# A change to a kernel

A Trainium2 kernel in Tile. Each change is traced through the code before it is run; then its result is given, and at the end why.

## The inputs

From the reference program:

~~~python
D_MODEL = 1024
BATCH = 1
SEQ = 512
DEPTH = 2
N_MIXERS = 2
N_HEADS = 16
HEAD_DIM = D_MODEL // N_HEADS
Q_BLOCK = 128
SSM_GROUP = 16
N_GROUPS = D_MODEL // SSM_GROUP
STATE = 64
D_FF = ((8 * D_MODEL // 3 + 127) // 128) * 128
CONV_W = 3
N_ATTN = (DEPTH + 1) // 2
N_SSM = DEPTH // 2
EPS = 1e-6
DT_MIN = 1e-3
DT_MAX = 1e-1
kernel_name = "hybrid_stickbreak_s5_convffn_adaln"
_drawn_inputs = setup_inputs
def setup_inputs(seed: int = 0) -> dict:
    key = jax.random.key(seed)
    ks = iter(jax.random.split(key, 40))
    nrm = lambda shape, std: jax.random.normal(next(ks), shape, jnp.float32) * std
    D, G, P, H, F = D_MODEL, N_GROUPS, STATE, SSM_GROUP, D_FF
    n_idx = jnp.arange(P, dtype=jnp.float32)
    inp = {}
    inp["x"] = nrm((BATCH, SEQ, D), 1.0)
    inp["c"] = nrm((BATCH, D), 1.0)
    inp["norm_mix"] = 1.0 + nrm((DEPTH, D), 0.02)
    inp["norm_ffn"] = 1.0 + nrm((DEPTH, D), 0.02)
    inp["w_mod"] = nrm((DEPTH, D, 6 * D), 0.5 * D ** -0.5)
    inp["b_mod"] = nrm((DEPTH, 6 * D), 0.02)
    inp["w_qkv"] = nrm((N_ATTN, D, 3 * D), D ** -0.5)
    inp["w_o_attn"] = nrm((N_ATTN, D, D), D ** -0.5)
    inp["w_in_ssm"] = nrm((N_SSM, D, D), D ** -0.5)
    inp["a_re"] = -0.5 + nrm((N_SSM, G, P), 0.01)
    inp["a_im"] = math.pi * n_idx + nrm((N_SSM, G, P), 0.01)
    inp["log_dt"] = jax.random.uniform(next(ks), (N_SSM, G), jnp.float32,
                                       math.log(DT_MIN), math.log(DT_MAX))
    inp["b_re"] = nrm((N_SSM, G, P, H), (2 * H) ** -0.5)
    inp["b_im"] = nrm((N_SSM, G, P, H), (2 * H) ** -0.5)
    inp["c_re"] = nrm((N_SSM, G, H, P), (2 * P) ** -0.5 * 4.0)
    inp["c_im"] = nrm((N_SSM, G, H, P), (2 * P) ** -0.5 * 4.0)
    inp["d_skip"] = nrm((N_SSM, D), 1.0)
    inp["w_glu"] = nrm((N_SSM, D, D), D ** -0.5)
    inp["b_glu"] = nrm((N_SSM, D), 0.02)
    inp["w_o_ssm"] = nrm((N_SSM, D, D), D ** -0.5)
    inp["w_up"] = nrm((DEPTH, D, 2 * F), D ** -0.5)
    inp["conv_w"] = nrm((DEPTH, CONV_W, 2 * F), CONV_W ** -0.5)
    inp["conv_b"] = nrm((DEPTH, 2 * F), 0.02)
    inp["w_down"] = nrm((DEPTH, F, D), F ** -0.5)
    inp["norm_out"] = 1.0 + nrm((D,), 0.02)
    inp["w_fin"] = nrm((D, 2 * D), 0.5 * D ** -0.5)
    inp["b_fin"] = nrm((2 * D,), 0.02)
    return inp
def setup_inputs(seed=0):
    import zlib
    import numpy as np
    out = dict(_drawn_inputs(seed))
    spreads = {}
    factors = {'norm_mix': 8.0,
     'norm_ffn': 7.087,
     'a_re': 64.0,
     'b_im': 2.688,
     'c_im': 2.677,
     'b_glu': 64.0,
     'conv_b': 7.45,
     'norm_out': 8.333,
     'b_re': 2.978,
     'c_re': 2.949,
     'b_fin': 2.902}
    for name, (base, spread) in spreads.items():
        noise = np.random.default_rng([zlib.crc32(name.encode()), seed]).standard_normal(out[name].shape)
        drawn = base * np.exp(spread * noise) if base else spread * noise
        out[name] = __import__('jax').numpy.asarray(drawn.astype(out[name].dtype))
    for name, factor in factors.items():
        out[name] = (out[name] * factor).astype(out[name].dtype)
    return out
~~~

## The kernel

This version passes the check below. Parts that the changes do not touch are left out, as marked.

~~~python
import math
from contextlib import ExitStack, contextmanager
import concourse.bass as bass
import concourse.tile as tile
from concourse import mybir
F32 = mybir.dt.float32
F32R = mybir.dt.float32r
BF16 = mybir.dt.bfloat16
I32 = mybir.dt.int32
AF = mybir.ActivationFunctionType
ALU = mybir.AluOpType
PSUM = bass.MemoryType.PSUM
DRAM = bass.MemoryType.DRAM
P = 128
T = 512
D = 1024
KD = D // P
F = 2816
NF = F // P
NH = 16
HD = 64
NG = 64
NPAIR = NG // 2
GROUPS = (8, 8, 6)
CH = 8
NC = T // CH
EPS = 1e-6
# ... lines 28 to 40 stand in the diff
APIN = 7
FILL = (4, 7, 10, 14)
FILL0 = (8, 10, 12, 14)
FILL7 = (6, 9, 12, 15)
TST = (0, 2, 3)
FINK = 5
FINV = 1
FINA = 8
FINS = 8
FINT = 1
FINL = 1
FORD = (0, 1, 2, 3, 4, 5, 6, 7)
# ... lines 53 to 59 stand in the diff
TAIL = 3
# ... lines 61 to 67 stand in the diff
_COLS = [("c0", KD), ("norm_mix", 2 * KD), ("norm_ffn", 2 * KD), ("b_mod", 96), ("norm_out", KD),
         ("b_fin", 16), ("b_glu", KD), ("conv_w", 2 * 3 * 2 * NF), ("conv_b", 2 * 2 * NF),
         ("d_skip", KD), ("log_dt", NPAIR), ("a_re", NPAIR), ("a_im", NPAIR)]
_OFF = {}
_n = 0
for _k, _w in _COLS:
# ... lines 74 to 78 left out
def trunk(tc, I, out, tap=lambda *a: None):
    with ExitStack() as ctx:
        _trunk(ctx, tc, I, out, tap)
def _trunk(ctx, tc, I, out, tap):
    nc = tc.nc
    V, S, G, PE, SP = nc.vector, nc.scalar, nc.gpsimd, nc.tensor, nc.sync
# ... lines 85 to 91 left out
    mm = pool("mm", 6, space=PSUM)
    aux = pool("aux", 2, space=PSUM)
    dram = pool("dram", space=DRAM)
    def bank(p=None, name="ps"):
        p = p or mm
        return p.tile([P, 512], F32, tag="b", name=name)
# ... lines 98 to 104 left out
    SP.dma_start(crow, I["c"])
    for k in range(KD):
        SP.dma_start(x[k], I["xT"][k * P:(k + 1) * P, :])
# ... lines 108 to 118 left out
    pin = {"head": []}
    line = {}
    def follow(eng, fn):
        with tc.issue_after(line[eng].ins) if eng in line else ExitStack():
            line[eng] = fn()
        return line[eng]
    def load_w(src, n=D, name="w", own=None, lined=False):
        raw = wp.tile([P, D], F32, tag="wraw", bufs=3, name=name + "_r")
        if own:
            wh, wl = (own.tile([P, D], F32R, tag=name + g, name=name + g) for g in ("_h", "_l"))
        else:
            wh = wp.tile([P, D], F32R, tag="wH", bufs=NW, name=name + "_h")
            wl = wp.tile([P, D], F32R, tag="wL", bufs=NW, name=name + "_l")
        pin["load"] = SP.dma_start(raw[:, :n], src)
        order = follow if lined else lambda eng, fn: fn()
        order("S", lambda: S.activation(wh[:, :n], raw[:, :n], AF.Copy))
        pin["split"] = order("V", lambda: V.tensor_tensor(wl[:, :n], raw[:, :n], wh[:, :n].bitcast(F32), ALU.subtract))
        return wh, wl
    def mm3(ps, lhs, rhs, start, stop, pinned=False):
        (ah, al), (bh, bl) = lhs, rhs
        ins = PE.matmul(ps, ah, bh, start=start, stop=False)
        if pinned:
            tc.keep_in_program_order(ins)
        PE.matmul(ps, ah, bl, start=False, stop=False)
        PE.matmul(ps, al, bh, start=False, stop=stop)
    def head_w(srcs, nm):
        hx = ExitStack()
        own = hx.enter_context(tc.tile_pool(name=f"hw{nm}", bufs=1, side="right", reuse_waits="tile"))
        return hx, [load_w(src, name=f"{nm}{q}", own=own if q < 2 else None) for q, src in enumerate(srcs)]
    def wk(w, k):
        return w[0][:, k * P:(k + 1) * P], w[1][:, k * P:(k + 1) * P]
    raw = cp.tile([P, 112], F32, tag="modraw", name="modraw")
    mod = cp.tile([P, 112], F32, tag="mod", name="mod")
    G.memset(raw, 0.0)
    def gemv_step(col, pinned=True, w=None, load=True, lined=False):
        if w is None:
            w = gvp.tile([P, D], F32, tag="wg", bufs=2, name=f"wg{col}")
        if load:
            SP.dma_start(w, I["w_modT"][col * P:(col + 1) * P, :])
        mul = lambda: V.scalar_tensor_tensor(w, w, 1.0, cact, ALU.mult, ALU.mult, accum_out=raw[:, col:col + 1])
        ins = follow("V", mul) if lined else mul()
# ... lines 160 to 164 left out
    def mcol(l, v, j):
        return l * 48 + v * 8 + j
    bgq = []
    for l, v in [(0, 2), (0, 3), (0, 4), (0, 5)] + [(1, v) for v in range(6)] + [(2, 0), (2, 1)]:
        for j in range(KD):
            bgq.append((mcol(l, v, j), None))
        bgq.append((None, mcol(l, v, 0)))
    def bg(n, pinned=True, lined=False):
        while n > 0 and bgq:
            c, f = bgq.pop(0)
            if c is None:
                gemv_fin(f)
            else:
                gemv_step(c, pinned, lined=lined)
                n -= 1
        if bgq and bgq[0][0] is None:
            gemv_fin(bgq.pop(0)[1])
# ... lines 182 to 185 left out
    HALF = (slice(0, T // 2), slice(T // 2, T))
    FULL = slice(0, T)
    def new_acc():
        return np_.tile([P, T], F32, tag="acc", bufs=1, name="acc")
    def acc_sq(acc, k, cr=FULL):
        if k == 0:
            S.activation(acc[:, cr], x[0][:, cr], AF.Square)
        else:
            sq = np_.tile([P, T], F32, tag="sq", bufs=2, name="sq")
            S.activation(sq[:, cr], x[k][:, cr], AF.Square)
            V.tensor_tensor(acc[:, cr], acc[:, cr], sq[:, cr], ALU.add)
    def rstd_new(acc):
        return dict(acc=acc, ps=bank(aux, "stat"), dg=np_.tile([P, T], F32, tag="dg", bufs=1, name="dg"), bc={})
# ... lines 199 to 203 left out
    def rstd_y(R, cr, pinned=False, more=(), between=lambda: None):
        t0, t1 = cr.start // P, cr.stop // P
        ps = R["ps"]
        parts = [R["acc"]] + list(more)
        for q, part in enumerate(parts):
            if q:
                between()
            for i in range(t0, t1):
                ins = PE.matmul(ps[:, i:i + 1], part[:, i * P:(i + 1) * P], ones[:, 0:1], start=q == 0 and (i == t0 or len(parts) == 1), stop=q == len(parts) - 1 and (i == t1 - 1 or q == 0))
# ... lines 213 to 222 left out
    def rstd_stat(R, cr, pinned=False):
        t0, t1 = cr.start // P, cr.stop // P
        dg = R["dg"]
        y = rstd_y(R, cr, pinned)
        for i in range(t0, t1):
# ... lines 228 to 234 stand in the diff
        R["bc"][cr.start] = bc
    def new_h():
        hh = [hp_.tile([P, T], F32R, tag=f"hH{k}", name=f"hH{k}") for k in range(KD)]
        hl = [hp_.tile([P, T], F32R, tag=f"hL{k}", name=f"hL{k}") for k in range(KD)]
        return hh, hl
    def half_cols(ap, cr):
        return ap.rearrange("p (j c) -> p j c", j=CH)[:, :, cr.start // CH:cr.stop // CH]
    def norm_tile(h, k, bc, a, b, cr=FULL, pinned=False, first=None, mid=None):
# ... lines 243 to 249 stand in the diff
        keep(pin["nt"])
        if first:
            first()
        act = S.activation(hh, t, AF.Identity, bias=b[:, k:k + 1], scale=a[:, k:k + 1])
        keep(act)
        aff = S.activation(u, t, AF.Identity, bias=b[:, k:k + 1], scale=a[:, k:k + 1])
        keep(aff)
        if mid:
            mid()
        dve = V.tensor_tensor(hl, u, hf, ALU.subtract)
        keep(dve)
# ... lines 261 to 275 stand in the diff
            for ins in pin["head"][-1] if pins is None else pins:
                st.enter_context(tc.issue_after(ins.ins))
            yield
    def resid(mt, ps, gate, cr, acc2, perm, lined=False):
        xs, pv = x[mt][:, cr], ps[:, cr]
        if perm:
            xs = xs.rearrange("p (c j) -> p j c", j=CH)
            pv = half_cols(ps, cr)
        add = lambda: V.scalar_tensor_tensor(xs, pv, gate, xs, ALU.mult, ALU.add)
        follow("V", add) if lined else add()
        if acc2 is not None:
            acc_sq(acc2, mt, cr)
    def out_proj(wsrc, rhs, gcol, acc2, nm, tail=TAIL, perm=False, n=D, after=lambda: None, part=(), last=None, head=None, getw=None, step=lambda: None):
        nk = len(rhs)
        whole = KD - (tail if acc2 is not None else 0)
        lined = getw is not None
        getw = getw or (lambda mt: load_w(wsrc(mt), n=n, name=f"{nm}{mt}"))
        def cols(ap, cr):
            return half_cols(ap, cr) if perm and cr != FULL else ap[:, cr]
        def run(ps, w, cr, mid={}, k0=0, pinned=False):
            for k in range(k0, nk):
                if k in mid:
                    mid[k]()
                mm3(cols(ps, cr), wk(w, k), (cols(rhs[k][0], cr), cols(rhs[k][1], cr)), k == 0, k == nk - 1, k in mid or pinned)
        def gate(mt):
            return mod[:, gcol + mt:gcol + mt + 1]
        part = list(part)
        if not part:
            for mt in range(NHOLD):
                w, ps = getw(mt), bank(name=f"{nm}{mt}")
                for k in range(nk - 1):
                    mm3(ps, wk(w, k), rhs[k], k == 0, False, True)
                part.append((w, ps, nk - 1))
        for mt in range(whole):
            if mt < len(part):
                w, ps, k0 = part[mt]
            else:
                w, ps, k0 = getw(mt), bank(name=f"{nm}{mt}"), 0
            run(ps, w, FULL, k0=k0, pinned=mt < len(part))
            step()
            resid(mt, ps, gate(mt), FULL, acc2, perm, lined)
            after()
        ws = [(mt, getw(mt), bank(name=f"{nm}{mt}")) for mt in range(whole, KD)]
        if acc2 is None:
            return None
        if head:
            pin["hw"] = head_w(*head)
        sqrt_table()
        R = rstd_new(acc2)
        ca, cb = HALF
        for mt, w, ps in ws:
            run(ps, w, ca, pinned=True)
            resid(mt, ps, gate(mt), ca, acc2, perm)
        for q, (mt, w, ps) in enumerate(ws):
# ... lines 330 to 332 left out
            if q == 2:
                mid[MIDK if nk > 6 else MIDN] = lambda: rstd_bc(R, ca, aux, True)
            run(ps, w, cb, mid, pinned=True)
            if last and mt == KD - 1:
                resid(mt, ps, gate(mt), cb, None, perm)
                last(R)
            else:
                resid(mt, ps, gate(mt), cb, acc2, perm)
        return R
    def up_src(l, i, s):
        r = (l * 2 * NF + 2 * i + s) * P
        return I["w_up"][r:r + P, :]
    def ffn(l, R, prep=None, last=None, hook=lambda: None):
# ... lines 346 to 356 stand in the diff
                todo += [(up_src(l, i, s), D, f"up{l}_{i}_{s}") for i in range(max(i0, 2), i0 + gn) for s in range(2)]
                todo += [(I["w_down"][(l * KD + mt) * P:(l * KD + mt + 1) * P, i0 * P:(i0 + gn) * P], gn * P, f"dn{l}_{gi}_{mt}") for mt in range(KD)]
                i0 += gn
            made = []
            def split_next(lined=True):
                if todo:
                    src, n, nm = todo.pop(0)
                    made.append(load_w(src, n=n, name=nm, lined=lined))
            def take():
                if not made:
                    split_next(False)
                return made.pop(0)
            def conv(i, s, ps):
# ... lines 370 to 374 left out
                follow("S", lambda: S.activation(ca, ps, AF.Identity, bias=small[:, cb:cb + 1], scale=tapw[2]))
                for q in (1, 2):
                    follow("V", lambda: V.scalar_tensor_tensor(ca[:, q:], ps[:, :T - q], tapw[2 - q], ca[:, q:], ALU.mult, ALU.add))
                return ca
            def unit_out(i, j, pss, nxt=lambda: None):
                cg = conv(i, 0, pss[0])
                nxt()
                follow("S", lambda: S.activation(cg, cg, AF.Silu))
                cv = conv(i, 1, pss[1])
                m = fp.tile([P, T], F32, tag="gm", bufs=1, name="gm")
                follow("V", lambda: V.tensor_tensor(m, cg, cv, ALU.mult))
# ... lines 386 to 388 left out
                follow("S", lambda: S.activation(gh, m, AF.Copy))
                follow("V", lambda: V.tensor_tensor(gl, m, gh.bitcast(F32), ALU.subtract))
                return gh, gl
            i0 = 0
            step = None
            credit = [0.0]
            def pace(us):
                credit[0] += us
                while credit[0] >= PACE:
                    credit[0] -= PACE
                    step()
            line.clear()
            for gi, gn in enumerate(GROUPS):
                gs = []
                i = i0
# ... lines 404 to 418 stand in the diff
                    pin["prep"] = [pin["split"]]
                    for q in range(2):
                        gs.append(unit_out(q, q, [hd[2 * q + s][3] for s in range(2)]))
                    i = 2
                    step = prep(fc) if prep else (lambda: None)
                for i in range(i, i0 + gn):
                    av = []
                    for s in range(2):
                        w, ps = take(), bank(name=f"up{l}_{i}_{s}")
                        for k in range(KD):
# ... lines 429 to 435 stand in the diff
                    if l == 0 and gi < 2:
                        bg(1, lined=True)
                    pace(5.4)
                head = None
                if gi == 2 and prep:
                    while step():
                        pass
                    head = [I["w_in"][bi * P:(bi + 1) * P, :] for bi in range(4)], "win"
                R2 = out_proj(lambda mt: I["w_down"][(l * KD + mt) * P:(l * KD + mt + 1) * P, i0 * P:(i0 + gn) * P], gs, mcol(l, 5, 0),
                         acc2 if gi == 2 else None, f"dn{l}_{gi}_", tail=TAIL + (FINT if last else 0), n=gn * P, after=after, last=last if gi == 2 else None, head=head,
                         getw=lambda mt: take(), step=split_next)
                i0 += gn
            while step():
                pass
        return R2
    def attention(acc, late):
        with ExitStack() as ac:
            ap = ac.enter_context(tc.tile_pool(name="attn", bufs=1, reuse_waits="tile"))
            wgs = ap.tile([P, 4, D], F32, tag="vn", name="wgs")
            def wload(v, k):
                c = mcol(0, v, k)
                pe_pin(SP.dma_start(wgs[:, (2 * k + 1 - v) % 4, :], I["w_modT"][c * P:(c + 1) * P, :]))
            wload(1, 0)
            SP.dma_start(consts, I["consts"])
            SP.dma_start(small[:, :NMOD], I["small"][:, :NMOD])
            wload(0, 0)
            a = cp.tile([P, KD], F32, tag="Amix0", name="Amix0")
            def loads(k):
# ... lines 464 to 466 left out
                pin["load"] = SP.dma_start(raw, I["w_v"][k * P:(k + 1) * P, :])
                pe_pin(pin["load"])
                return raw
            def high(k):
                w = [wp.tile([P, D], F32R, tag=f"w{g.upper()}", bufs=NW, name=f"wv{k}_{g}") for g in "hl"]
                pe_pin(S.activation(w[0], raws[k], AF.Copy))
                return w
            def gv(v, k):
                gemv_step(mcol(0, v, k), True, wgs[:, (2 * k + 1 - v) % 4, :], False)
                c = mcol(0, v, k)
# ... lines 477 to 479 left out
            def gain(k):
                wn = sm("norm_mix", k, 1)
                pe_pin(S.activation(a[:, k:k + 1], mod[:, mcol(0, 1, k):mcol(0, 1, k) + 1], AF.Identity, bias=wn, scale=wn))
            def prods(k, w):
                for i in vo:
                    nb, tt = divmod(i, 4)
                    mm3(vb[i], (h[0][k][:, tt * P:(tt + 1) * P], h[1][k][:, tt * P:(tt + 1) * P]),
                        (w[0][:, nb * 512:(nb + 1) * 512], w[1][:, nb * 512:(nb + 1) * 512]), k == 0, k == KD - 1, k == 0)
            R = rstd_new(acc)
            R["bc"] = {0: bank(aux, "rbc"), T // 2: bank(name="rbc")}
            rb = np_.tile([P, T], F32, tag="sq", bufs=2, name="rb")
            gv(1, 0)
            spare = bank(name="spare")
# ... lines 493 to 496 left out
            y = rstd_y(R, FULL, True, late)
# ... lines 498 to 500 left out
            for cr in HALF:
                pe_pin(PE.matmul(R["bc"][cr.start][:, cr], ones, R["dg"][:, cr], start=True, stop=True))
            idle(NIDLE[2])
            raw0 = wp.tile([P, D], F32, tag="wraw", bufs=3, name="wv0_r")
            pe_pin(SP.dma_start(raw0, I["w_v"][0:P, :]))
# ... lines 506 to 519 left out
            for n, i in enumerate(vo):
                vb[i] = bank(mm if n < 6 else aux, f"v{i}")
            raws = {1: loads(1)}
            SP.dma_start(small[:, NMOD:], I["small"][:, NMOD:])
            raws[2] = loads(2)
            for q, cr in enumerate(HALF):
                norm_tile(h, 0, R["bc"][cr.start], a, mod[:, 0:KD], cr, pinned=True, mid=lambda: low0(q))
            for cr in HALF:
                pe_pin(S.activation(rb[:, cr], R["bc"][cr.start][:, cr], AF.Copy))
# ... lines 529 to 531 left out
            for k in range(1, KD):
# ... lines 533 to 542 left out
                norm_tile(h, k, rb, a, mod[:, 0:KD], FULL, True, first, mid)
                prods(k, w)
                w = nxt[0]
            last_load = pin["load"]
            G.memset(maskb[:, :T - P], 0.0)
            G.tensor_scalar(maskb[:, T - P:], maskf, -1.0, 1.0, ALU.mult, ALU.add)
# ... lines 549 to 558 left out
            for b in range(2):
                for h2 in range(2):
                    G.memset(kz[b][h2][(1 - h2) * HD:(2 - h2) * HD].bitcast(F32), 0.0)
            with behind_head([last_load]):
                SP.dma_start(sV[0:1, :].rearrange("o (a b) -> (o a) b", a=16), kz[0][0][HD:HD + 16, :D // 16].bitcast(F32))
# ... lines 564 to 578 left out
            def proj(pr):
                units, r = [], [None, None]
                qk[pr] = r
                def unit(s, w, ps, k):
                    mm3(ps, wk(w, k), (h[0][k], h[1][k]), k == 0, k == KD - 1)
# ... lines 584 to 591 left out
                    for h2, (t, own, other) in enumerate(((st[0], lo, hi), (st[1], hi, lo))):
                        S.activation(t[own], ps[own], AF.Copy)
                        if s:
                            if DUP == "d":
                                SP.dma_start(t[other], t[own])
                            elif DUP == "s":
                                S.activation(t[other], ps[own], AF.Copy)
                            else:
                                (V if DUP == "v" else G).tensor_copy(t[other], t[own])
# ... lines 601 to 604 left out
                for nm in QK:
                    s = "qk".index(nm)
                    w = load_w(I["w_qk"][(2 * pr + s) * P:(2 * pr + s + 1) * P, :], name=f"w{nm}{pr}")
                    ps = bank(name=f"{nm}{pr}")
                    units += [lambda s=s, w=w, ps=ps, k=k: unit(s, w, ps, k) for k in range(KD)]
                return units
            def z_row(pr, i):
                qs, ks = qk[pr]
                if i == 0:
                    wts[pr] = [[None] * 4 for _ in range(2)]
# ... lines 615 to 617 left out
                for h2 in range(2):
                    z = bank(mm if (i, h2) in ZM else aux, f"z{pr}_{i}_{h2}")
# ... lines 620 to 622 left out
                    zs.append(z)
                for h2 in range(2):
                    om = ap.tile([P, T], F32, tag="om", bufs=OMB, name="om")
                    S.activation(om[:, :n], zs[h2][:, :n], AF.Sigmoid, scale=-scale)
                    pin["scan"] = V.tensor_tensor_scan(om[:, :n][:, ::-1], om[:, :n][:, ::-1], maskb[:, T - n:][:, ::-1], 1.0, ALU.mult, ALU.max)
                    wts[pr][h2][i] = om
            wT = {}
            def t_grp(pr, gi):
                js = ((0,), (1,), (2, 3))[gi]
                for h2 in range(2):
                    pt = bank(aux if pr >= TAUX else mm, name=f"t{pr}_{h2}_{gi}")
# ... lines 634 to 642 left out
                    wT[pr, h2, gi] = t
            po = {}
            def av(pr, js):
                if 0 in js:
                    po[pr] = bank(name=f"o{pr}")
                for j in js:
                    for h2 in range(2):
                        src = wT[pr, h2, min(j, 2)]
                        src = src[:, 256:384] if j == 3 else src[:, :T - j * P]
                        hd = (2 * pr + h2) * HD
                        ins = PE.matmul(po[pr][h2 * HD:(h2 + 1) * HD, j * P:], vn[:, j, hd:hd + HD], src, start=j == 0, stop=j == 3)
                        if pr >= APIN:
                            pe_pin(ins)
                if 3 in js and pr >= 6:
                    S.activation(oh[pr], po[pr], AF.Copy)
                    V.tensor_tensor(ol[pr], po[pr], oh[pr].bitcast(F32), ALU.subtract)
# ... lines 659 to 663 left out
            def window(pr, units, fill=FILL):
                n, done = len(units), 0
                pv = pr - 1
                for st, share in enumerate(fill):
                    want = -(-n * share // 16)
                    for u in units[done:want]:
                        u()
                    done = max(done, want)
                    if pv >= 0:
                        if st == TST[0]:
                            t_grp(pv, 0)
                            t_grp(pv, 1)
                        if st == TST[1]:
                            av(pv, (0, 1))
                            t_grp(pv, 2)
                        if st == TST[2]:
                            av(pv, (2, 3))
                    if pr < 8 and st < 4:
                        z_row(pr, st)
                for u in units[done:]:
                    u()
            def wsrc(mt):
                return I["w_oa"][mt * P:(mt + 1) * P, :]
            for u in proj(0):
                u()
            part = []
            for pr in range(7):
                units = proj(pr + 1)
                if pr == 6:
                    part = [[load_w(wsrc(mt), name=f"wo{mt}"), None] for mt in range(2)]
                window(pr, units, FILL if pr else FILL0)
                if pr < 5:
                    with behind_head([last_load]):
                        bg(BGA)
            oh, ol = new_h()
            def wo_unit(mt, k):
                if not k:
                    part[mt][1] = bank(name=f"wo{mt}")
                if k not in have:
                    have.add(k)
                    S.activation(oh[k], oT[k], AF.Copy)
                    V.tensor_tensor(ol[k], oT[k], oh[k].bitcast(F32), ALU.subtract)
                mm3(part[mt][1], wk(part[mt][0], k), (oh[k], ol[k]), k == 0, False, APIN < 8)
            have = {6, 7}
            def wo_units(ks, mts):
# ... lines 709 to 720 stand in the diff
    sT = dram.tile([8, P, 8, P], F32, tag="sT", name="sT")
    sR = dram.tile([8, P, 2, 256], F32, tag="sR", name="sR")
    sL = dram.tile([2, 8, NPAIR * P], F32, tag="sL", name="sL")
    decay = cp.tile([P, NPAIR], F32, tag="decay", name="decay")
    def ssm_prep(fc):
        pp = fc.enter_context(tc.tile_pool(name="prep", bufs=1, reuse_waits="tile"))
        E = G
        def cmul(orr, oi, ar, ai, br, bi, t1, t2, e=E):
# ... lines 729 to 736 left out
        def gen():
# ... lines 738 to 741 left out
            pt_ = tc1.enter_context(tc.tile_pool(name="prept", bufs=1, reuse_waits="tile"))
            def v32(tag, n=NPAIR, dt=F32):
                return pt_.tile([P, n], dt, tag=tag, name=tag)
            def expo(dst, src):
# ... lines 746 to 748 left out
                V.tensor_scalar(xx, src, -87.0, 88.0, ALU.max, ALU.min)
# ... lines 750 to 783 left out
            for q in range(4):
                for ri, u in enumerate((co, si)):
                    V.tensor_tensor(pw[:, ri, 1 << q, :], mag, u[:, q, :], ALU.mult)
# ... lines 787 to 790 left out
            for n, base in ((1, 2), (3, 4)):
                m0, m1 = (pw[:, ri, base:base + 1, :].to_broadcast([P, n, NPAIR]) for ri in range(2))
# ... lines 793 to 815 left out
            def lf_out():
                pt = bank(aux, "ptl")
# ... lines 818 to 821 left out
                SP.dma_start(sL.rearrange("r (s a) (q n) -> (a q) (r s) n", s=2, n=P), lt)
            HP = NPAIR // 2
            for hb in range(2):
                ps_ = slice(hb * HP, (hb + 1) * HP)
                tb = pt_.tile([P, 2, HP, NC], F32, tag="tb", name="tb")
                tt = pt_.tile([P, 2, HP, 32], F32, tag="tt", name="tt")
                E.memset(tb[:, 0, :, 0:1], 1.0)
                E.memset(tb[:, 1, :, 0:1], 0.0)
                for q in range(6):
                    n = 1 << q
                    e0, e1 = bcast(co[:, 3 + q, ps_], n), bcast(si[:, 3 + q, ps_], n)
                    cmul(tb[:, 0, :, n:2 * n], tb[:, 1, :, n:2 * n], tb[:, 0, :, :n], tb[:, 1, :, :n], e0, e1, tt[:, 0, :, :n], tt[:, 1, :, :n])
                    if q > 3:
                        yield
# ... lines 836 to 842 stand in the diff
            kza = pb.tile([P, 2, 112 + P], F32, tag="kz", name="kz")
            bda = pb.tile([P, 2, 2, 4, 32], F32, tag="bd", name="bd")
            E.memset(kza[:, :, :112], 0.0)
            E.memset(bda, 0.0)
            t1 = pb.tile([P, 4 * 144], F32, tag="t1", name="t1")
# ... lines 848 to 850 left out
            for ri in range(2):
                SP.dma_start(ball[:, ri].rearrange("p a b -> p (a b)"), I[("b_re", "b_im")[ri]])
# ... lines 853 to 855 left out
            def direct(bi, bd, cl):
                pk = bank(aux, f"pk{bi}")
                for ri in range(2):
                    for q in range(4):
                        pe_pin(PE.matmul(pk[q * 32:(q + 1) * 32, :P], bd[:, ri, q, :], cl[:, ri, q, 0:8, :].rearrange("p a h -> p (a h)"), start=ri == 0, stop=ri == 1))
# ... lines 861 to 863 left out
                for j in range(8):
                    SP.dma_start(sT[bi].rearrange("(h j) g c -> j g h c", j=8)[j], kz[:, 112 - 16 * j:240 - 16 * j])
            def held(out, in_):
                tc.keep_in_program_order(SP.dma_start(out, in_))
            def load_bl(bi):
# ... lines 869 to 871 left out
                for ri in range(2):
                    held(lam[:, ri, :], sL[ri, :, cs].rearrange("(o j) x -> o j x", o=1).to_broadcast([16, 8, 512]))
                    held(bt[:, ri, :], I[("b_reT", "b_imT")[ri]][:, cs].rearrange("h (o x) -> h o x", o=1).to_broadcast([16, 8, 512]))
                return lam, bt
            def cl_out(bi, cl):
                for ri in range(2):
                    for g2 in range(2):
                        held(sC[bi, ri * 64:ri * 64 + 64].rearrange("n (q g) c -> g n q c", g=2)[g2],
                             cl[g2 * 64:g2 * 64 + 64, ri, :, 1:, :].rearrange("n q a h -> n q (a h)"))
            owe = None
            nxt = load_bl(0)
            for bi in range(8):
# ... lines 884 to 886 left out
                bc = pb.tile([P, 2, 4, 16], F32, tag="bc", name="bc")
                for ri in range(2):
                    held(bc[:, ri].rearrange("p a b -> p (a b)"), I[("c_re", "c_im")[ri]][:, bi * 64:(bi + 1) * 64])
# ... lines 890 to 893 left out
                held(sB[bi].rearrange("p r n -> p (r n)"), bl.rearrange("p r n -> p (r n)"))
# ... lines 895 to 904 left out
                def cv(ri):
                    return bc[:, ri].rearrange("p q (o h) -> p q o h", o=1).to_broadcast([P, 4, 9, 16])
# ... lines 907 to 920 left out
            tc2.close()
        g = gen()
        def step():
            try:
                with behind_head(), behind_head(pin["prep"]):
# ... lines 926 to 932 left out
    def ssm(R):
        b = mod[:, mcol(1, 0, 0):mcol(1, 0, 0) + KD]
        a = scale_of("norm_mix", 1, mcol(1, 1, 0))
        h = new_h()
        with ExitStack() as zc:
            zp = zc.enter_context(tc.tile_pool(name="ssz", bufs=1, reuse_waits="tile"))
            zf = [zp.tile([P, T], F32, tag=f"z{k}", name=f"z{k}") for k in range(KD)]
            blk = [dict() for _ in range(8)]
            with ExitStack() as sc:
                tp = sc.enter_context(tc.tile_pool(name="sst", bufs=1, reuse_waits="tile"))
                def load_scan(bi):
# ... lines 944 to 957 stand in the diff
                    load_out(bi)
                hx, ws = pin["hw"]
                hd = [(ws[bi], bank(name=f"u{bi}")) for bi in range(4)]
                head_mm(R, h, a, b, hd)
                hx.close()
                sp = sc.enter_context(tc.tile_pool(name="ssm", bufs=1, reuse_waits="tile"))
                dense = []
                def run(n):
                    for q in range(min(n, len(dense))):
                        dense.pop(0)()
                def mm(*q, **kw):
                    pe_pin(PE.matmul(*q, **kw))
                def u_out(bi, ps):
# ... lines 971 to 975 left out
                    pin["u"] = SP.dma_start(u.rearrange("p g c -> p (g c)"), sU[bi].rearrange("j (h g) c -> h j (g c)", g=8))
                for bi in range(4):
                    u_out(bi, hd[bi][1])
                u_loads = pin["u"]
                bg(2)
# ... lines 981 to 985 left out
                def st_scan(bi):
# ... lines 987 to 990 left out
                    pv = bank(aux, name=f"pv{bi}")
                    for q in range(4):
                        for ri in range(2):
                            for g2 in range(2):
                                mm(pv[g2 * 64:g2 * 64 + 64, ri * 256 + q * 64:ri * 256 + q * 64 + 64],
                                   d["B"][:, ri, q * P + g2 * 64:q * P + g2 * 64 + 64], u[:, 2 * q + g2, :], start=True, stop=True)
# ... lines 997 to 1005 left out
                    for ri in range(2):
                        V.tensor_tensor(m1[:, ri], m1[:, ri], m2[:, ri], (ALU.add, ALU.subtract)[ri])
                        V.tensor_tensor_scan(vr[:, ri], rho, m1[:, ri], 0.0, ALU.mult, ALU.add)
# ... lines 1009 to 1011 left out
                    for ri in range(2):
                        pin["comb"] = V.tensor_tensor(s1[:, ri], s1[:, ri], s2[:, ri], (ALU.subtract, ALU.add)[ri])
                    st = d["st"] = sts[bi % 2]
                    for ri in range(2):
                        for g2 in range(2):
                            S.activation(st[ri * 64:ri * 64 + 64].rearrange("p (q g) c -> p q g c", g=2)[:, :, g2, 1:],
                                         s1[g2 * 64:g2 * 64 + 64, ri].rearrange("p (q c) -> p q c", q=4)[:, :, :NC - 1], AF.Copy)
                def st_out(bi):
                    d = blk[bi]
                    u, st = d["u"], d["st"]
                    py = bank(aux, name=f"py{bi}")
                    for src, tab in ((u, "T"), (st, "C")):
                        for q in range(4):
                            for g2 in range(2):
                                mm(py[g2 * 64:g2 * 64 + 64, q * P:(q + 1) * P], src[:, 2 * q + g2, :], d[tab][:, 2 * q + g2, :],
                                   start=tab == "T" and q == 0, stop=tab == "C" and q == 3)
# ... lines 1028 to 1038 left out
                def u_units(bi):
                    with behind_head(pin["head"][HEADW[bi - 4]]):
                        w = load_w(I["w_in"][bi * P:(bi + 1) * P, :], name=f"win{bi}")
                    ps = bank(name=f"u{bi}")
                    def unit(k):
                        mm3(ps, wk(w, k), (h[0][k], h[1][k]), k == 0, k == KD - 1, True)
# ... lines 1045 to 1047 left out
                def glu_units(k):
                    with behind_head([u_loads]):
                        w = load_w(I["w_gluk"][k * P:(k + 1) * P, :], n=NGLU * P, name=f"wglk{k}")
                    S.activation(zh[0][k], zf[k], AF.Copy)
                    V.tensor_tensor(zh[1][k], zf[k], zh[0][k].bitcast(F32), ALU.subtract)
                    dense.extend(lambda mt=mt: mm3(gb[mt], wk(w, mt), (zh[0][k], zh[1][k]), k == 0, k == KD - 1, True) for mt in range(NGLU))
                def glu_w(mt):
                    return load_w(I["w_glu"][(mt - NGLU) * P:(mt - NGLU + 1) * P, :], name=f"wgl{mt}")
                u_units(4)
                u_units(5)
                run(UPRE)
# ... lines 1059 to 1061 left out
                run(USTG[0])
                st_scan(1)
                u_units(7)
                run(USTG[1])
                pz = bank(name="pz")
                gb = None
                for s_ in range(2, 10):
# ... lines 1069 to 1087 stand in the diff
                    mm3(g5, wk(gw, k), (zh[0][k], zh[1][k]), k == 0, False, True)
                glu_units(KD - 1)
                run(100)
                mm3(g5, wk(gw, KD - 1), (zh[0][KD - 1], zh[1][KD - 1]), False, True, True)
                gb.append(g5)
            gp = zc.enter_context(tc.tile_pool(name="ssg", bufs=1, reuse_waits="tile"))
            gz = []
            for mt in range(KD):
                if mt < len(gb):
                    ps = gb[mt]
                else:
                    w = glu_w(mt)
                    ps = bank(name=f"glu{mt}")
                    for k in range(KD):
                        mm3(ps, wk(w, k), (zh[0][k], zh[1][k]), k == 0, k == KD - 1)
                sg = gp.tile([P, T], F32, tag="sg", bufs=2, name="sgl")
                S.activation(sg, ps, AF.Sigmoid, bias=sm("b_glu", mt, 1))
                V.tensor_tensor(sg, sg, zf[mt], ALU.mult)
                gh = gp.tile([P, T], F32R, tag=f"gzH{mt}", name=f"gzH{mt}")
                gl = gp.tile([P, T], F32R, tag=f"gzL{mt}", name=f"gzL{mt}")
# ... lines 1108 to 1115 stand in the diff
    S.activation(crow, crow, AF.Silu)
    sqrt_table()
    pc = [bank(name=f"pc{q}") for q in range(2)]
    for q in range(2):
        pe_pin(PE.matmul(pc[q], ones[0:1, :], crow[:, q * 512:(q + 1) * 512], start=True, stop=True))
    late = []
    for k in range(KD):
        sq = acc if k == 0 else np_.tile([P, T], F32, tag=("sq", "nt1")[k % 2], bufs=2, name="sq")
        S.activation(sq, x[k], AF.Square)
        if k >= NACC:
            late.append(sq)
# ... lines 1127 to 1132 left out
    R = attention(acc, late)
    for k in range(KD):
        tap(f"x1_{k}", x[k])
    R = ffn(0, R, prep=ssm_prep)
    for k in range(KD):
        tap(f"x2_{k}", x[k])
    R = ssm(R)
    for k in range(KD):
        tap(f"x3_{k}", x[k])
    b = mod[:, mcol(2, 0, 0):mcol(2, 0, 0) + KD]
# ... lines 1143 to 1145 left out
    with ExitStack() as fctx:
        F_ = {}
        def hook():
            bg(1000)
            gctx.close()
            op = F_["op"] = fctx.enter_context(tc.tile_pool(name="fin", bufs=1, side="right", reuse_waits="tile"))
            F_["a"] = scale_of("norm_out", 0, mcol(2, 1, 0))
            sF = dram.tile([D], F32, tag="sF", name="sF")
            SP.dma_start(sF.rearrange("(k p) -> p k", p=P), b)
            F_["brow"] = op.tile([P, D], F32, tag="brow", name="brow")
            SP.dma_start(F_["brow"], sF.rearrange("(o d) -> o d", o=1).to_broadcast([P, D]))
        ca, cb = HALF
        def last(R):
            op, a, brow = F_["op"], F_["a"], F_["brow"]
            bcs = op.tile([P, H], F32, tag="bcs", name="bcs")
            bci = S.activation(bcs, R["bc"][0][:, ca], AF.Copy)
# ... lines 1162 to 1164 left out
            for k in range(KD - 1):
                G.tensor_scalar(xa[k], x[k][:, cb], a[:, k:k + 1], 0.0, ALU.mult, ALU.add)
            S.activation(xa[KD - 1], x[KD - 1][:, cb], AF.Copy, scale=a[:, KD - 1:KD])
            pt = [bank(name=f"fin{q}") for q in range(4)]
# ... lines 1169 to 1175 left out
            for q, k in enumerate(FORD):
                t = op.tile([P, H], F32, tag="t", bufs=4, name="ft")
                with behind_head([sqi] if k else [bci]), behind_head([R["nsd"]]) if q >= FINA else ExitStack():
                    if k < FINV:
                        V.tensor_tensor(t, x[k][:, ca], R["bc"][0][:, ca], ALU.mult)
                    else:
                        G.tensor_tensor(t, x[k][:, ca], bcs, ALU.mult)
                    if q < FINS:
                        S.activation(o2[k // 2][:, k % 2, :], t, AF.Identity, bias=b[:, k:k + 1], scale=a[:, k:k + 1])
                    else:
                        G.tensor_scalar(o2[k // 2][:, k % 2, :], t, a[:, k:k + 1], b[:, k:k + 1], ALU.mult, ALU.add)
                if FORD.index(k ^ 1) < q:
                    SP.dma_start(out_t[(k & 6) * P:((k & 6) + 2) * P, :].rearrange("(k p) t -> p k t", p=P), o2[k // 2])
            n = D // FINC
            for q in [(1, n - 1)] + [(tt, c) for tt in range(2) for c in range(n) if (tt, c) != (1, n - 1)]:
                tt, c = q
                cs = slice(c * FINC, (c + 1) * FINC)
                src = pt[2 * tt + c * FINC // 512][:, c * FINC % 512:c * FINC % 512 + FINC]
                o = op.tile([P, FINC], F32, tag="on", bufs=2 * n, name="fn")
                if q == (1, n - 1) and FINL:
                    S.activation(o, src, AF.Copy, scale=y[:, tt:tt + 1])
                    G.tensor_tensor(o, o, brow[:, cs], ALU.add)
                else:
                    V.scalar_tensor_tensor(o, src, y[:, tt:tt + 1], brow[:, cs], ALU.mult, ALU.add)
                SP.dma_start(out_n[tt * P:(tt + 1) * P, cs], o)
        ffn(1, R, last=last, hook=hook)
def _layout(i):
# ... lines 1203 to 1214 left out
    perm = g.transpose(0, 2, 1, 3).reshape(D)
    small = {
# ... lines 1217 to 1222 left out
        "b_glu": vec(i["b_glu"][0][perm]),
# ... lines 1224 to 1236 left out
    up = [pack(i["w_up"][l]).reshape(2, NF, P, D).transpose(1, 0, 2, 3).reshape(2 * F, D) for l in range(2)]
    glu = i["w_glu"][0][perm][:, perm]
    a = {
        "xT": i["x"][0].T,
        "c": i["c"],
        "small": np.concatenate([small[k] for k, _ in _COLS], axis=1),
# ... lines 1243 to 1276 left out
~~~

## The check

Each version is built for the chip and then run in the instruction-level simulator with its race detector on. The run must end, and the outputs must be finite and agree with the reference within bounds. A version can fail by a data race, a semaphore race, a deadlock, NaN or inf, wrong values, a read of memory that it has not written, or a refusal by the build. The simulator fills memory that was never written with NaN and refuses most reads of bytes that still belong to an earlier tile. Tile gives a tile its slot at its first write; tiles of one tag take their slots in the order in which the code first writes them, while other ready work may be reordered; a deadlock over slots is found when the kernel is built.

## Change 1, to the kernel above

~~~diff
--- before.py
+++ after.py
@@ -28,13 +28,14 @@
 NW = 5
 MIDK = 1
 STATK = 0
-HEADK = 5
+HEADK = 6
+HEADS = (1, 2)
 HEADB = (3, 2)
-HEADW = (4, 7, 10, 12)
-UPRE = 10
+HEADW = (4, 8, 11, 13)
+UPRE = 12
 NACC = 6
 NIDLE = (7, 4, 4)
-USTG = (7, 8)
+USTG = (6, 7)
 BGU = 2
 PACE = 12.0
 NHOLD = 2
@@ -53,7 +54,7 @@
 FINC = 512
 NGLU = 5
 NU = 4
-NPRE = 4
+NPRE = 3
 KPRE = 5
 NWT = 4
 MIDN = 2
@@ -61,7 +62,6 @@
 DUP = 's'
 QK = 'kq'
 BGA = 5
-BGW = 1
 ZM = ((1, 0), (1, 1), (3, 0), (3, 1))
 OMB = 9
 TAUX = 7
@@ -228,7 +228,7 @@
             ins = V.tensor_scalar(dg[:, i * P:(i + 1) * P], ident, y[:, i - t0:i - t0 + 1], None, ALU.mult)
         return ins
     def rstd_bc(R, cr, pl, pinned=False):
-        bc = R["bc"].get(0) or bank(pl, "rbc")
+        bc = bank(pl, "rbc")
         ins = PE.matmul(bc[:, cr], ones, R["dg"][:, cr], start=True, stop=True)
         if pinned:
             pe_pin(ins)
@@ -243,7 +243,9 @@
         n = cr.stop - cr.start
         t = np_.tile([P, T], F32, tag="nt1", bufs=2, name="nt1")[:, :n]
         u = np_.tile([P, T], F32, tag="nt2", bufs=1, name="nt2")[:, :n]
-        pin["nt"] = V.tensor_tensor(t, x[k][:, cr], bc[:, cr], ALU.mult)
+        for part in HALF if cr == FULL and isinstance(bc, dict) else (cr,):
+            src = bc[part.start] if isinstance(bc, dict) else bc
+            pin["nt"] = V.tensor_tensor(t[:, part.start - cr.start:part.stop - cr.start], x[k][:, part], src[:, part], ALU.mult)
         hh, hl = h[0][k][:, cr], h[1][k][:, cr]
         hf = hh.bitcast(F32)
         keep = pe_pin if pinned else lambda ins: None
@@ -261,15 +263,18 @@
         pin["head"].append([act, aff, dve])
     def head_mm(R, h, a, b, hd):
         pin["head"] = []
-        for cr in HALF + (FULL,):
-            for k in range(HEADK) if cr != FULL else range(HEADK, KD):
-                if cr.start == 0 and k == 2:
+        todo = [(k, HALF[0]) for k in range(HEADK)] + [(k, HALF[1]) for k in range(HEADK)] + [(k, FULL) for k in range(HEADK, KD)]
+        made = 0
+        for n, (k, cr) in enumerate(todo):
+            while made < (min(n + 3, HEADK) if cr == HALF[0] else n + 1):
+                norm_tile(h, todo[made][0], R["bc"], a, b, todo[made][1])
+                made += 1
+            for q, (w, ps) in enumerate(hd):
+                if cr == HALF[0] and (k, q) == HEADS:
                     rstd_stat(R, HALF[1], True)
-                norm_tile(h, k, R["bc"][0], a, b, cr)
-                for q, (w, ps) in enumerate(hd):
-                    if cr == HALF[0] and (k, q) == HEADB:
-                        rstd_bc(R, HALF[1], None, True)
-                    mm3(ps[:, cr], wk(w, k), (h[0][k][:, cr], h[1][k][:, cr]), k == 0 and cr.start == 0, k == KD - 1)
+                if cr == HALF[0] and (k, q) == HEADB:
+                    rstd_bc(R, HALF[1], mm, True)
+                mm3(ps[:, cr], wk(w, k), (h[0][k][:, cr], h[1][k][:, cr]), k == 0 and cr.start == 0, k == KD - 1)
     @contextmanager
     def behind_head(pins=None):
         with ExitStack() as st:
@@ -346,11 +351,9 @@
         b = mod[:, mcol(l, 3, 0):mcol(l, 3, 0) + KD]
         a = scale_of("norm_ffn", l, mcol(l, 4, 0))
         h = new_h()
-        acc2 = new_acc()
+        acc2 = new_acc(); print("ACC", sum(q[0] is not None for q in bgq))
         with ExitStack() as fc:
             fp = fc.enter_context(tc.tile_pool(name=f"ffn{l}", bufs=1, reuse_waits="tile"))
-            def up_w(i, s):
-                return load_w(up_src(l, i, s), name=f"up{l}_{i}_{s}"), bank(name=f"up{l}_{i}_{s}")
             todo = []
             i0 = 0
             for gi, gn in enumerate(GROUPS):
@@ -404,15 +407,10 @@
                 if gi == 2:
                     hook()
                 if gi == 0:
-                    if l:
-                        hx, ws = pin["hw"]
-                        hd = [(q, s, ws[2 * q + s], bank(name=f"up{l}_{q}_{s}")) for q in range(2) for s in range(2)]
-                    else:
-                        hx = None
-                        hd = [(q, s) + up_w(q, s) for q in range(2) for s in range(2)]
+                    hx, ws = pin["hw"]
+                    hd = [(q, s, ws[2 * q + s], bank(name=f"up{l}_{q}_{s}")) for q in range(2) for s in range(2)]
                     head_mm(R, h, a, b, [q[2:] for q in hd])
-                    if hx:
-                        hx.close()
+                    hx.close()
                     for q in range(4):
                         with behind_head(pin["head"][HEADW[q]]):
                             split_next(False)
@@ -429,7 +427,7 @@
                             mm3(ps, wk(w, k), (h[0][k], h[1][k]), k == 0, k == KD - 1)
                         av.append(ps)
                     gs.append(unit_out(i, i - i0, av, split_next))
-                    if l or i - i0 < (0, 3, 4)[gi]:
+                    if l or i - i0 < (8, 0, 3)[gi]:
                         bg(BGU if l else 1, lined=True)
                     pace(11.0)
                 def after():
@@ -709,12 +707,12 @@
                 return [lambda mt=mt, k=k: wo_unit(mt, k) for k in ks for mt in mts]
             part.append([load_w(wsrc(2), name="wo2"), None])
             window(7, wo_units(range(KPRE), range(3)), FILL7)
-            part.append([load_w(wsrc(3), name="wo3"), None])
             with behind_head([pin["scan"]]):
                 bg(6, False)
-            window(8, wo_units(range(KPRE), (3,)) + wo_units(range(KPRE, 7), range(4)))
-            acc2 = new_acc()
-            R = out_proj(wsrc, list(zip(oh, ol)), mcol(0, 2, 0), acc2, "wo", part=[(w, ps, 7) for w, ps in part], after=lambda: bg(BGW))
+            window(8, wo_units(range(KPRE, 7), range(3)))
+        acc2 = new_acc(); print("ACC", sum(q[0] is not None for q in bgq))
+        R = out_proj(wsrc, list(zip(oh, ol)), mcol(0, 2, 0), acc2, "wo", part=[(w, ps, 7) for w, ps in part],
+                     head=([up_src(0, q, s) for q in range(2) for s in range(2)], "upo"))
         return R
     sB = dram.tile([8, P, 2, 512], F32, tag="sB", name="sB")
     sC = dram.tile([8, P, 8, P], F32, tag="sC", name="sC")
@@ -836,7 +834,7 @@
                     if hb == 0 and q == 4:
                         lf_out()
                 for ri in range(2):
-                    SP.dma_start(sR[hb * 4:(hb + 1) * 4, :, ri, :].rearrange("b p n -> p b n"), tb[:, ri].rearrange("p (b q) c -> p b (q c)", b=4))
+                    G.dma_start(sR[hb * 4:(hb + 1) * 4, :, ri, :].rearrange("b p n -> p b n"), tb[:, ri].rearrange("p (b q) c -> p b (q c)", b=4))
             tc1.close()
             tc2 = ExitStack()
             pb = tc2.enter_context(tc.tile_pool(name="prepb", bufs=1, reuse_waits="tile"))
@@ -944,14 +942,14 @@
                     d = blk[bi]
                     d["B"] = tp.tile([P, 2, 512], F32, tag="pB", bufs=2, name="pB")
                     d["R"] = tp.tile([P, 2, 256], F32, tag="pR", bufs=2, name="pR")
-                    SP.dma_start(d["B"].rearrange("p r n -> p (r n)"), sB[bi].rearrange("p r n -> p (r n)"))
-                    SP.dma_start(d["R"].rearrange("p r n -> p (r n)"), sR[bi].rearrange("p r n -> p (r n)"))
+                    for g, src in (("B", sB), ("R", sR)):
+                        follow("P", lambda: SP.dma_start(d[g].rearrange("p r n -> p (r n)"), src[bi].rearrange("p r n -> p (r n)")))
                 def load_out(bi):
                     d = blk[bi]
                     d["T"] = tp.tile([P, 8, P], F32, tag="pT", bufs=2, name="pT")
                     d["C"] = tp.tile([P, 8, P], F32, tag="pC", bufs=2, name="pC")
-                    SP.dma_start(d["T"].rearrange("p r n -> p (r n)"), sT[bi].rearrange("p r n -> p (r n)"))
-                    SP.dma_start(d["C"].rearrange("p r n -> p (r n)"), sC[bi].rearrange("p r n -> p (r n)"))
+                    for g, src in (("T", sT), ("C", sC)):
+                        follow("P", lambda: SP.dma_start(d[g].rearrange("p r n -> p (r n)"), src[bi].rearrange("p r n -> p (r n)")))
                 for bi in range(2):
                     load_scan(bi)
                 for bi in range(2):
@@ -1069,19 +1067,20 @@
                     st_out(s_ - 2)
                     if s_ < 8:
                         st_scan(s_)
-                        load_out(s_)
                     if s_ + 1 < 8:
                         load_scan(s_ + 1)
+                    if s_ < 8:
+                        load_out(s_)
                     if s_ > 2:
                         if s_ == 3:
                             zh = new_h()
                             gb = [bank(name=f"glu{mt}") for mt in range(NGLU)]
                         glu_units(s_ - 3)
-                    run(1)
+                    run(2)
                     st_tr(s_ - 2)
                     if s_ >= 8:
                         with behind_head([pin["comb"]]):
-                            bg(12 - s_, False)
+                            bg(3, False)
                     run(100)
                 gw, g5 = glu_w(NGLU), bank(aux, name=f"glu{NGLU}")
                 for k in range(KD - 1):
@@ -1108,8 +1107,10 @@
                 S.activation(gh, sg, AF.Copy)
                 V.tensor_tensor(gl, sg, gh.bitcast(F32), ALU.subtract)
                 gz.append((gh, gl))
+                if mt >= len(gb):
+                    bg(1)
             acc2 = new_acc()
-            R = out_proj(lambda mt: I["w_os"][mt * P:(mt + 1) * P, :], gz, mcol(1, 2, 0), acc2, "wos", perm=True, after=lambda: bg(min(1, sum(q[0] is not None for q in bgq) - 24)),
+            print("OP", sum(q[0] is not None for q in bgq)); R = out_proj(lambda mt: I["w_os"][mt * P:(mt + 1) * P, :], gz, mcol(1, 2, 0), acc2, "wos", perm=True, after=lambda: bg(min(1, sum(q[0] is not None for q in bgq) - 24)),
                          head=([up_src(1, q, s) for q in range(2) for s in range(2)], "uph"))
         return R
     acc = new_acc()
~~~

### Trace

1. Hunks in order.
 - Constants: HEADK 5→6, HEADS added, HEADW (4,8,11,13), UPRE 12, USTG (6,7), NPRE 3, BGW removed.
 - `rstd_bc`: always takes a new bank from `pl`, tag "b".
 - `norm_tile`: accepts a dict of two broadcast banks. A full-width tile uses two multiplies.
 - `head_mm`: one list `todo`, look-ahead of up to three tiles, second broadcast bank from `mm`.
 - `ffn`: prints; both layers take their head weights from `pin["hw"]`; background share (0,3,4)→(8,0,3).
 - attention: the wo3 part is dropped; out_proj moves out of the `attn` pool, gains `head=` and loses `after`.
 - ssm_prep: the sR store moves to the gpsimd queue.
 - ssm: loads are chained with `follow("P", ...)`; load_scan comes before load_out; run(2); bg(3, False) replaces bg(12 - s_, False); bg(1) is added in the gate loop; a print.

2. Constants and `head_mm`. `todo` has 6+6+2 = 14 entries. At n=0 `made` goes to 3; at n=3 it reaches min(6,6)=6; at n=5 it stays 6; at n=6 it becomes 7, the first second-half tile. Does a second-half tile read `bc[256]` before it exists? `rstd_bc(R, HALF[1], mm, True)` is called at (k,q)=(3,2), so n=3, after the stat at (1,2). n=13 makes tile 14. `pin["head"]` then has indices 0..13, and HEADW's largest is 13, so the index is legal.

3. `norm_tile` slices. A half with cr.start=256 writes `t[:, 0:256]` and reads `bc[256][:, 256:512]`, the columns that the matmul wrote. A full tile reads 0:256 from bank 0 and 256:512 from the other. Attention passes an AP or tile, so `isinstance` is false there. One PSUM input per VectorE instruction is legal.

4. PSUM slots. In the head, `mm` holds four hd banks and rbc, five of 6. `aux` holds stat and the first rbc, two of 2. Inside `ssm` a local `def mm` exists, but `head_mm` sits in `_trunk` and sees the pool. In ssm, u4 takes the sixth bank and u5 needs a released one, such as rbc's, last read by norm tile 13, which is written earlier. Later pz plus five gb fill 6. No cycle appears.

5. Head weights for layer 0. Does `pin["hw"]` exist before `ffn(0)`? `if head: pin["hw"] = head_w(*head)` runs in attention's out_proj, so yes. Two pairs get own tags (16 KiB on the right side) and two go to wH/wL. The three tail weights plus two make 5 = NW. The `attn` pool is closed by then; `oh, ol` come from `hp_` and out_proj reads only those. Part rows carry k0=7, and units 0..6 for three mts are issued by the two windows. With `part` of 3, mt 3 and 4 load afresh.

6. Fifth splits. After head_mm, `split_next` asks for four wH slots: three free, and the fourth waits for the head matmuls, which need only norm tile 13. That load is issued behind tile 13, so ScalarE is not blocked ahead of its own producer.

7. sR store. `G.dma_start` reads `tb`, with no cast; SBUF to DRAM is allowed from that queue. Later reads of sR go through Tile's dependency.

8. Load chain. At s_=2: st_scan(2), load_scan(3), load_out(2). load_scan(3) needs the pB slot of block 1, read by st_scan(1), earlier; load_out(2) needs pT of block 0, read by st_out(0), earlier. Each wait points back in program order. The lambda is called at once, so `g` and `src` bind correctly.

9. Background queue. Does each modulation group still finish before it is read? bgq has 12×8 = 96 columns: (0,2),(0,3),(0,4),(0,5),(1,0)…(1,5),(2,0),(2,1). A group reaches `mod` only through `gemv_fin`, queued after its eighth column. Counting printed calls, before the change: attention 5×5 + 6 + 5 (after) = 36; ffn(0): 0+8+3+8+4 = 23, giving 59; ssm 2+4+3 = 9, giving 68. In out_proj `min(1, remaining-24)` runs five times: remaining 28→24, then 0. Total 72, exactly through (1,4).

10. After the change: attention 25+6 = 31, as `after` is gone. ffn(0): gi=0 has i=2..7, all with i-i0 < 8, so 6; after, 8; gi=1, 0 and after 8; gi=2, 3. That is 25, giving 56. ssm: bg(2) gives 58; s_=8 and s_=9 give 3 each, 64; `gb` has 5+1 = 6 entries, so mt=6,7 give 2, total 66.

11. The out_proj of ssm: whole = 8-3 = 5, so `after` runs five times. Remaining 30: min(1,6)=1, then 29→5, 28→4, 27→3, 26→2, each 1. The total is 71, with 25 remaining. Needs met earlier: (0,4) at 24 ≤ 31, gate (0,5) at 32 ≤ 37, (1,1) at 48 ≤ 56, gate (1,2) at 56 ≤ 66. The next need is 72.

12. Next reader: `ffn(1)` begins `a = scale_of("norm_ffn", l, mcol(l, 4, 0))`, columns 80..87 of `mod`. Its eighth column (1,4,7) and the group's `gemv_fin` are still in bgq. The next printed call to bg is in ffn's unit loop, after scale_of and the head. `raw` is zeroed by `G.memset(raw, 0.0)`, but `mod` has no printed memset, so columns 80..87 have no printed earlier writer. Could an unseen line call bg once more? The bodies of scale_of, gemv_fin and some ssm lines are left out; all printed calls give 71, and the old schedule lands on 72 without any hidden call.

13. Consequence. `mod` is a persistent tile in `cp`, so its unwritten bytes are not an earlier tile's; the simulator's fill there is NaN. scale_of carries it into `a`, then `act` and `aff` of the head tiles, then the residual and output. The late write by the queue comes after that read, so it cannot help.

14. Weighing: slots, banks, indices and queue order close. The one fault is a count: 71 columns where 72 are needed before ffn(1), certain on every schedule if no left-out line adds a bg. It is expected to show as NaN from the never-written gain columns; a report as an unwritten read is the near alternative.

Verdict before the run: it produces NaN or inf (chance of passing: 24 in 100).

### Result

The version read memory that it had not written, or went out of bounds.

~~~text
RuntimeError: Attempt to read data for sbuf tensor mod_108 (id: 22) accessed memory that's uninitialized
~~~

## Trying a fix

Step 12 found this fault: the message's uninitialized mod_108 is the tile `mod`, whose columns 80 to 87 `scale_of("norm_ffn", l, mcol(l, 4, 0))` reads at 71 finished columns. The repair must supply the 72nd before `ffn(1)`; the `s_ >= 8` call is already issued behind `pin["comb"]`.

~~~diff
--- before.py
+++ after.py
@@ -1081,5 +1081,5 @@
                     if s_ >= 8:
                         with behind_head([pin["comb"]]):
-                            bg(3, False)
+                            bg(4, False)
                     run(100)
                 gw, g5 = glu_w(NGLU), bank(aux, name=f"glu{NGLU}")
~~~

The two calls now take 8 columns, so the count goes 58, 66, then 68 after the gate loop. The cap in `after` lets four more through and stops at 72 with 24 left, and that call pops the group's `gemv_fin`. The gates and gains read earlier stay covered. Risks are a left-out line that changes the count, or a second fault in `ffn(1)` that the stop hid; the `wg` slots are reused as before. Chance of passing: 87 in 100.

The patched version passed the check.

The run confirms that one column more in each of the two `s_ >= 8` calls is enough; the patched version was not run on a chip. That `scale_of` is the reader rests on its left-out body. The patch cures the fault and gives up only the change's share of 3 per step. The `bg(1)` of the gate loop would be another place. No hunk was tested alone.

## Why change 1 failed

The rule is the message's and the stated check's: for a read like that of `mod` by `scale_of`, the bytes must be written before they are read. A queued group of 8 columns reaches `mod` only through its `gemv_fin`, so the ninth group needs 72 columns before the read in `ffn(1)`. The kernel before the change reached exactly 72: 36+23+9+4. A chip would be harmed as well: the gain would come from whatever those bytes held, and the later write follows the read in program order.

The trace in hindsight. The cause was right; the predicted form was not. Steps 9 to 12 decided it, and their counts recompute: 72 before the change, 71 after it, 72 needed.

Step 13 is false: "scale_of carries it into `a`, then `act` and `aff`". The simulator refused the read of uninitialized `mod`, so nothing was carried onward. Step 14 is false in its ranking: "expected to show as NaN"; the unwritten read it called "the near alternative" is what came.

Steps 12 to 14 leaned on the left-out body of `scale_of` and on no left-out line calling `bg`. The failure, and the pass of the patched version, whose edit only adds one column in each of the calls at `s_` 8 and 9, bear the count out. The trace named no second fault.

To carry over. When a change moves work between calls that drain a shared queue, recount the total at each point where a result is read, including a cap such as `min(1, remaining - 24)` and the number of times its callback runs. If one column is missing, the whole group stays unwritten.
